# A change to a kernel

A Trainium2 kernel in raw Bass. Each change is traced through the code before it is run; then its result is given, and at the end why.

## The inputs

From the reference program:

~~~python
D_MODEL = 1024
BATCH = 1
SEQ = 256
DEPTH = 1
DEC_BATCH = 8
DEC_SEQ = 1
PAST_LEN = 2048
PAGE_SIZE = 128
CONV_DIM = D_MODEL
CONV_W = 3
HEAD_DIM = 64
N_HEADS = D_MODEL // HEAD_DIM
N_KV = max(N_HEADS // 8, 1)
GROUP = N_HEADS // N_KV
WINDOW = 128
ATTN_BLOCK = 128
ATTN_SCALE = HEAD_DIM ** -0.5
N_BUCKETS = 32
MAX_DISTANCE = 128
NEG_INF = -1e30
N_EXPERTS = 32
TOP_K = 4
D_EXPERT = D_MODEL
SWIGLU_ALPHA = 1.702
SWIGLU_LIMIT = 7.0
MOE_BLOCK = 128
EPS = 1e-5
IN_SPLITS = (CONV_DIM, CONV_DIM, CONV_DIM, N_HEADS * HEAD_DIM, N_KV * HEAD_DIM, N_KV * HEAD_DIM, D_MODEL, D_MODEL)
IN_DIM = sum(IN_SPLITS)
kernel_name = 'hybrid_shortconv_swa_moe_step'
_drawn_inputs = setup_inputs
def setup_inputs(seed: int = 0) -> dict:
    key = jax.random.key(seed)
    ks = jax.random.split(key, 24)
    def nrm(k, shape, s):
        return jax.random.normal(k, shape, jnp.float32) * s
    win_buf = min(WINDOW, PAST_LEN)
    return {
        'x_prompt': nrm(ks[0], (BATCH, SEQ, D_MODEL), 1.0),
        'x_sample': nrm(ks[1], (DEC_BATCH, DEC_SEQ, D_MODEL), 1.0),
        'state_conv': nrm(ks[2], (DEPTH, DEC_BATCH, CONV_W - 1, CONV_DIM), 1.0),
        'cache_k_win': nrm(ks[3], (DEPTH, DEC_BATCH, win_buf, N_KV, HEAD_DIM), 1.0),
        'cache_v_win': nrm(ks[4], (DEPTH, DEC_BATCH, win_buf, N_KV, HEAD_DIM), 1.0),
        'rel_bias': nrm(ks[5], (N_BUCKETS, N_HEADS), 0.5),
        'attn_norm_w': 1.0 + nrm(ks[6], (DEPTH, D_MODEL), 0.01),
        'w_in': nrm(ks[7], (DEPTH, D_MODEL, IN_DIM), D_MODEL ** -0.5),
        'conv_w': nrm(ks[8], (DEPTH, CONV_W, CONV_DIM), CONV_W ** -0.5),
        'q_norm_w': 1.0 + nrm(ks[9], (DEPTH, HEAD_DIM), 0.01),
        'k_norm_w': 1.0 + nrm(ks[10], (DEPTH, HEAD_DIM), 0.01),
        'sinks': nrm(ks[11], (DEPTH, N_HEADS), 0.5),
        'w_out': nrm(ks[12], (DEPTH, D_MODEL, D_MODEL), D_MODEL ** -0.5),
        'ffn_norm_w': 1.0 + nrm(ks[13], (DEPTH, D_MODEL), 0.01),
        'w_router': nrm(ks[14], (DEPTH, D_MODEL, N_EXPERTS), D_MODEL ** -0.5),
        'b_router': nrm(ks[15], (DEPTH, N_EXPERTS), 0.01),
        'w_up': nrm(ks[16], (DEPTH, N_EXPERTS, D_MODEL, 2 * D_EXPERT), D_MODEL ** -0.5),
        'b_up': nrm(ks[17], (DEPTH, N_EXPERTS, 2 * D_EXPERT), 0.01),
        'w_down': nrm(ks[18], (DEPTH, N_EXPERTS, D_EXPERT, D_MODEL), D_EXPERT ** -0.5),
        'b_down': nrm(ks[19], (DEPTH, N_EXPERTS, D_MODEL), 0.01),
    }
def setup_inputs(seed=0):
    import zlib
    import numpy as np
    out = dict(_drawn_inputs(seed))
    spreads = {}
    factors = {'q_norm_w': 8.0,
     'k_norm_w': 4.485,
     'sinks': 41.36,
     'b_up': 8.0,
     'b_down': 8.0,
     'b_router': 2.928}
    for name, (base, spread) in spreads.items():
        noise = np.random.default_rng([zlib.crc32(name.encode()), seed]).standard_normal(out[name].shape)
        drawn = base * np.exp(spread * noise) if base else spread * noise
        out[name] = __import__('jax').numpy.asarray(drawn.astype(out[name].dtype))
    for name, factor in factors.items():
        out[name] = (out[name] * factor).astype(out[name].dtype)
    return out
~~~

## The kernel

This version passes the check below. Parts that the changes do not touch are left out, as marked.

~~~python
from contextlib import ExitStack
import numpy as np
import concourse.bass as bass
from concourse import mybir
from concourse.alu_op_type import AluOpType as ALU
F32 = mybir.dt.float32
BF16 = mybir.dt.bfloat16
I32 = mybir.dt.int32
ACT = mybir.ActivationFunctionType
AX = mybir.AxisListType
D = 1024
SEQ, DEC = 256, 8
NT = SEQ + DEC
KT = D // 128
HD, NKV, GROUP = 64, 2, 8
NH = NKV * GROUP
WIN = 128
NBUCKET, MAXDIST = 32, 128
NE, TOPK = 32, 4
FF = 1024
EPS = 1e-5
NEG = -1e30
ALPHA, LIMIT = 1.702, 7.0
TOK = [(0, 128), (128, 128), (256, DEC)]
CAP = 64
# ... lines 26 to 28 left out
SLOT = 4096
# ... lines 30 to 51 left out
C_ID, C_BLK, C_TRI, C_ONE, C_IOTA, C_BUCKET, C_SEL, C_HEAD, C_N = 0, 128, 256, 384, 512, 577, 705, 739, 867
# ... lines 53 to 75 left out
    for c, (kind, half) in enumerate(groups):
# ... lines 77 to 82 left out
def plan():
    after = {n: [] for n in range(len(TILES))}
# ... lines 85 to 94 left out
    after[9].append(("cache_cols", 1))
    for u in range(len(UNITS)):
# ... lines 97 to 110 stand in the diff
    return steps
STEPS = plan()
COLS_FIRST = next(a for what, a in STEPS if what == "h_cols")
# ... lines 114 to 125 stand in the diff
PAIR_FILLS = 10
REGATHER = 4
OUTPUTS = [(0, 0), (1, 0), (0, 1), (1, 1)]
BY_ACT = ("cg", "gc", "ga")
# ... lines 130 to 136 stand in the diff
    def next(self):
        self.n = self.n + 1
        return self.n
def build(nc, x_prompt, x_sample, state_conv, cache_k, cache_v, rel_bias, attn_norm_w, w_in, conv_w, q_norm_w,
          k_norm_w, sinks, w_out, ffn_norm_w, w_router, b_router, w_up, b_up, w_down, b_down, consts,
          y_prompt, y_sample, conv_prompt, k_prompt, v_prompt, conv_sample, k_sample, v_sample):
    with ExitStack() as ctx:
        def sb(name, shape, dt=F32):
            return ctx.enter_context(nc.sbuf_tensor(name, shape, dt))
        def sem(name):
            return ctx.enter_context(nc.semaphore(name))
        ring = sb("ring", [128, SLOTS, SLOT])
        x = sb("x", [128, 3, D])
        hn = sb("hn", [128, 3, D])
        cst = sb("cst", [128, C_N])
        rows = sb("rows", [128, 128])
        cols = sb("cols", [128, V_N])
        rb = sb("rb", [NBUCKET, NH])
# ... lines 155 to 168 left out
        stat = sb("stat", [128, 64])
# ... lines 170 to 180 left out
        hT = one.take(KT * NT).rearrange("p (k n) -> p k n", k=KT)
# ... lines 182 to 186 left out
        qT = one.take(KT * NT).rearrange("p (k n) -> p k n", k=KT)
# ... lines 188 to 191 left out
        k_cache = ya.rearrange("p k n -> p (k n)")[:, 0:1024].rearrange("p (b f) -> p b f", b=DEC)
        v_cache = hn_flat[:, 1024:2048].rearrange("p (b f) -> p b f", b=DEC)
        k_cacheT = hn_flat[:, 2048:3072].rearrange("p (b s) -> p b s", b=DEC)
# ... lines 195 to 197 left out
        sprobT = sb("sprobT", [128, 128])
        xrow = conv_row
        xsT = hn[:, 2, :].rearrange("p (k s) -> p k s", k=KT)
# ... lines 201 to 218 left out
        sel = two.take(64).bitcast(BF16).rearrange("p (e s) -> p e s", e=2)
        NPOS = PASSES * NE + 2
        pick = late[:, 0:384].rearrange("p (m e s) -> p m e s", m=3, e=2)
# ... lines 222 to 224 left out
        s_parts = tmp[:].rearrange("p a n -> p (a n)")[:, 0:D // 2].bitcast(BF16)
# ... lines 226 to 228 left out
        s_pick = stab[:, 0:CAP].bitcast(BF16).rearrange("p (e s) -> p e s", e=2)
        lg = sb("lg", [128, 3, NE])
        mask = sb("mask", [128, 3, NE], BF16)
        count_w = sb("count_w", [128, 2, 128], BF16)
# ... lines 233 to 237 left out
        zeros = table.rearrange("p h s -> p (h s)")[:, 0:256].bitcast(BF16)
# ... lines 239 to 241 left out
        pA = ctx.enter_context(nc.psum_tensor("pA", [128, 2048], F32))
        pB = ctx.enter_context(nc.psum_tensor("pB", [128, 2, 512], F32))
        pM = ctx.enter_context(nc.psum_tensor("pM", [128, 2, 512], F32))
        rev_dram = nc.dram_tensor("rev_scratch", (NH, 3 * WIN), F32, kind="Internal")
# ... lines 246 to 251 stand in the diff
        ring_free = sem("ring_free")
        last_full = sem("last_full")
# ... lines 254 to 257 left out
        misc_full = sem("misc_full")
        misc_free = sem("misc_free")
# ... lines 260 to 264 left out
        norm_sq = sem("norm_sq")
        norm_in = sem("norm_in")
        norm_rt = sem("norm_rt")
# ... lines 268 to 273 stand in the diff
        sink_col_loaded = sem("sink_col_loaded")
        sq_ready = sem("sq_ready")
# ... lines 276 to 279 left out
        k_cache_loaded = sem("k_cache_loaded")
# ... lines 281 to 305 left out
        pick_ready = sem("pick_ready")
        s_pick_ready = sem("s_pick_ready")
# ... lines 308 to 313 stand in the diff
        gpick_ready = sem("gpick_ready")
        sel_ready = sem("sel_ready")
# ... lines 316 to 323 left out
        y_ready_dve = sem("y_ready_dve")
# ... lines 325 to 330 stand in the diff
            if c == 0:
# ... lines 332 to 342 left out
        def _(sp):
            sp.dma_start(x[:, 0, :], x_prompt[0, 0:128, :]).then_inc(x_loaded[0], 16)
            sp.dma_start(x[0:DEC, 2, :], x_sample.rearrange("b t d -> (b t) d")).then_inc(x_loaded[2], 16)
# ... lines 346 to 352 stand in the diff
                if c < W_IN_CHUNKS:
# ... lines 354 to 359 left out
                for dst, src in parts:
                    sp.dma_start(dst, src).then_inc(ring_full[c % SLOTS], 16)
# ... lines 362 to 369 left out
            def pair(pairs2, odd, i, last=False):
                for j in range(PAIR_CHUNKS):
# ... lines 372 to 374 left out
                    if last and j == PAIR_CHUNKS - 1:
                        half = SLOT // 2
# ... lines 377 to 404 left out
            def store(fills):
# ... lines 406 to 410 left out
                sp.dma_start(y_sample.rearrange("b t d -> (b t) d"), xs_row).then_inc(final_stored, 16)
            store(PRE_FILLS + PAIR_FILLS * (PAIRS - 1) + 1)
            sp.wait_ge(flag_ready, 1)
            over = sp.value_load(flag[0:1, 0:1], min_val=0, max_val=1)
            sp.wait_ge(final_stored, 80)
            with sp.If(over > 0):
# ... lines 417 to 420 left out
                store(PRE_FILLS + PAIR_FILLS * PAIRS * PASSES - 5)
                sp.wait_ge(final_stored, 160)
        @block.gpsimd
# ... lines 424 to 432 stand in the diff
                           ffn_norm_w.rearrange("(j p r) -> p j r", p=128, r=UP_ROWS)).then_inc(fnorm_loaded, 16)
            pool.wait_ge(rev_stored, 16)
            def load_table(t0):
                for kv in range(NKV):
                    h0 = kv * GROUP + t0
                    src = bass.AP(rev_dram, h0 * 3 * WIN, [[1, 128], [3 * WIN, 4], [1, 2 * WIN]])
                    pool.dma_start(table[:, 4 * kv:4 * kv + 4, :], src).then_inc(table_loaded, 16)
            load_table(0)
            pool.wait_ge(misc_free, FILL["h_cols", 0])
            pool.dma_start(v_cache, cache_v.rearrange("b s h d -> s b (h d)")).then_inc(v_cache_loaded, 16)
            pool.dma_start(conv_sample[0, :, 0, :], state_conv[:, 1, :]).then_inc(stored, 16)
            pool.dma_start(k_sample[0, :, 0:WIN - 1].rearrange("b s h d -> b (s h d)"),
                           cache_k[:, 1:WIN].rearrange("b s h d -> b (s h d)")).then_inc(stored, 16)
# ... lines 446 to 452 left out
            pool.wait_ge(misc_free, FILL["k_rows", 0])
# ... lines 454 to 457 left out
            pool.wait_ge(misc_free, FILL["conv_rows", 1])
            pool.dma_start(conv_prompt[0, 0], conv_row[0:2, :]).then_inc(stored, 16)
            pool.dma_start(conv_sample[0, :, 1, :], conv_row[2:2 + DEC, :]).then_inc(stored, 16)
            pool.wait_ge(misc_free, FILL["values", 3])
# ... lines 462 to 464 left out
            pool.wait_ge(stored, 16 * 8)
# ... lines 466 to 475 stand in the diff
            nc.scalar.activation(hn[:, 0, :], x[:, 0, :], ACT.Square, accum_out=stat[:, 0:1]).then_inc(norm_sq, 1)
            act.wait_ge(norm_in, 1)
            nc.scalar.activation(stat[:, 4:6], stat[:, 4:6], ACT.Sqrt).then_inc(norm_rt, 1)
            act.wait_ge(norm_inv, 1)
            nc.scalar.activation(hn[:, 1, :], x[:, 1, :], ACT.Copy, scale=stat[:, 9:10]).then_inc(h1_ready, 1)
            act.wait_ge(x_loaded[2], 16)
            nc.scalar.activation(hn[0:DEC, 2, :], x[0:DEC, 2, :], ACT.Square,
# ... lines 483 to 488 stand in the diff
                              bass.AP(sinks.tensor, sinks.offset + kv * GROUP, [[0, 128], [1, GROUP]])).then_inc(sink_loaded, 16)
            sigs = 0
            for what, a in STEPS:
                if what == "square_in":
                    act.wait_ge(tile_free_dve, 1 if a == 0 else a + 2)
                    if a >= 2:
                        act.wait_ge(misc_free, FILL["square", a - 2])
                    src = kT if a == 0 else qT[:, a - 1, :]
                    nc.scalar.activation(tmp[:, a % 2, :], src, ACT.Square).then_inc(sq_ready, 1)
                elif what == "qknorm":
                    act.wait_ge(misc_free, FILL["square", a])
# ... lines 500 to 548 left out
            for what, a in BRANCH:
                if what == "out":
                    a, half = a
# ... lines 552 to 558 left out
                    if h == 1:
                        ins.then_inc(norm_sq, 1)
                elif what == "rms":
                    r = TOK[a][1]
                    norms += 1
                    act.wait_ge(norm_in, 2 + norms)
                    nc.scalar.activation(stat[0:r, 8 + a:9 + a], stat[0:r, 8 + a:9 + a], ACT.Sqrt).then_inc(norm_rt, 1)
                    act.wait_ge(rms_ready, norms)
                    nc.scalar.activation(hn[0:r, a, :], x[0:r, a, :], ACT.Copy,
                                         scale=stat[0:r, 12 + a:13 + a]).then_inc(hn_ready, 1)
            for n, a in enumerate((2, 0, 1)):
                r = TOK[a][1]
# ... lines 571 to 576 stand in the diff
                    nc.scalar.activation(sig[:, e, :], glu[:, e, :], ACT.Sigmoid, scale=ALPHA).then_inc(sig_ready, 1)
                    if e == 0:
                        act.wait_ge(aT_full, 2 * g + 1)
                        nc.scalar.activation(aT[:, 0].rearrange("p r s -> p (r s)"), pA[:, 0:512], ACT.Copy).then_inc(aT_ready, 1)
                act.wait_ge(aT_full, 2 * g + 2)
                nc.scalar.activation(aT[:, 1].rearrange("p r s -> p (r s)"), pA[:, 1024:1536], ACT.Copy).then_inc(aT_ready, 1)
# ... lines 583 to 586 left out
                nc.scalar.activation(y_pair[64:128, 0:512], pB[0:64, 1, :], ACT.Copy).then_inc(y_ready, 1)
# ... lines 588 to 596 left out
        def _(dve):
            V = nc.vector
            step = Count(dve_step)
            def link(ins):
                ins.then_inc(dve_step, 1)
                dve.wait_ge(dve_step, step.next())
            misc = Count(misc_full)
            def misc_bank():
                n = misc.next()
                dve.wait_ge(misc_full, n)
                return pM[:, (n - 1) % 2, :]
            V.memset(zeros, 0.0).then_inc(warm_ready, 1)
# ... lines 609 to 615 left out
            link(V.scalar_tensor_tensor(out=hn[:, 1, :], in0=x[:, 1, :], scalar=1.0, in1=x[:, 1, :],
                                        op0=ALU.mult, op1=ALU.mult, accum_out=stat[:, 1:2]))
            dve.wait_ge(norm_sq, 1)
            V.tensor_scalar(stat[:, 4:6], stat[:, 0:2], 1.0 / D, EPS, ALU.mult, ALU.add).then_inc(norm_in, 1)
            dve.wait_ge(norm_rt, 1)
# ... lines 621 to 631 stand in the diff
                src = misc_bank()[:, 0:nk * r].rearrange("p (k n) -> p k n", k=nk)
                dst = hT[:, k0:k0 + nk, t0:t0 + r]
                if scale is None:
# ... lines 635 to 638 left out
            for what, a in STEPS:
                if what == "vectors":
                    V.tensor_copy(cols[:], misc_bank()[:, 0:V_N]).then_inc(misc_free, 1)
# ... lines 642 to 644 left out
                    V.tensor_copy(rev_down, rev_sb[:, 2 * WIN - 2:WIN - 2:-1]).then_inc(misc_free, 1)
                elif what == "h_cols":
# ... lines 647 to 652 stand in the diff
                    if kind in ("k", "q", "v"):
                        dve.wait_ge(tile_full, a + 1)
                        dst = {"k": kT, "v": vT, "q": qT[:, t, :]}[kind]
                        V.tensor_copy(dst, src).then_inc(tile_free_dve, 1)
                        if kind == "v":
                            dve.wait_ge(tile_free_dve, DVE_TILES[a] + 1)
                            V.tensor_copy(vR, vT[:, 0:SEQ][:, ::-1]).then_inc(v_turned, 1)
                    elif kind == "xin":
                        dve.wait_ge(tile_full, a + 1)
                        dve.wait_ge(tile_free_act, ACT_TILES[a])
                        V.tensor_tensor(cx[:, t, 2:], src, cx[:, t, 2:], ALU.mult).then_inc(tile_free_dve, 1)
# ... lines 664 to 761 left out
                elif what == "values":
                    q, t0 = UNITS[a]
                    b = misc_bank()
                    dst = ya[:].rearrange("p (kv j) n -> p kv j n", kv=NKV)
# ... lines 766 to 772 stand in the diff
                    dve.wait_ge(v_last_stored, 16)
                    V.scalar_tensor_tensor(out=sprob[:], in0=b[:, 0:128], scalar=HD ** -0.5, in1=stab[:],
                                           op0=ALU.mult, op1=ALU.add).then_inc(misc_free, 1)
# ... lines 776 to 779 left out
                    V.tensor_tensor(stat[:, 50:51], stat[:, 48:49], ssink[:], ALU.add).then_inc(sexp_in, 1)
                elif what == "s_norm":
# ... lines 782 to 784 left out
                    V.tensor_scalar(sprob[:], sprob[:], stat[:, 51:52], None, ALU.mult).then_inc(sprob_ready, 1)
# ... lines 786 to 801 left out
            V.tensor_copy(count_w[:].rearrange("p a n -> p (a n)"), cst[:, C_TRI:C_TRI + 256])
            dve.wait_ge(wr_loaded, 32)
            for k in range(KT):
                ins = V.tensor_scalar(w_router_sb[:, k, :], w_router_sb[:, k, :],
                                      cols[:, V_FNORM + k:V_FNORM + k + 1], None, ALU.mult)
            ins.then_inc(wr_ready, 1)
            def s_picks(place):
                iota = cst[0:96, C_IOTA:C_IOTA + CAP].unsqueeze(1)
                return V.tensor_tensor(s_pick[0:96], iota.to_broadcast([96, 2, CAP]),
                                       place.unsqueeze(2).to_broadcast([96, 2, CAP]), ALU.is_equal)
            fulls = norms = 0
            for what, a in BRANCH:
                if what == "out":
                    a, half = a
# ... lines 816 to 843 left out
                elif what == "s_split":
# ... lines 845 to 850 left out
                    link(V.tensor_copy(s_parts[0:DEC], h_s))
                    link(V.tensor_tensor(r_s, h_s, s_parts[0:DEC], ALU.subtract))
                    link(V.tensor_copy(p_s, r_s))
                    V.tensor_copy(s_parts[32:32 + DEC], p_s)
                    link(V.tensor_tensor(r_s, r_s, p_s, ALU.subtract))
                    V.tensor_copy(s_parts[64:64 + DEC], r_s).then_inc(s_parts_ready, 1)
                elif what == "count":
                    b = misc_bank()
                    if a == 0:
                        V.scalar_tensor_tensor(out=t32[0:DEC, 2, :], in0=b[0:DEC, NE:2 * NE], scalar=1.0,
                                               in1=mask[0:DEC, 2, :], op0=ALU.add, op1=ALU.mult)
                    V.scalar_tensor_tensor(out=t32[:, a, :], in0=b[:, 0:NE], scalar=1.0, in1=mask[:, a, :],
                                           op0=ALU.add, op1=ALU.mult).then_inc(misc_free, 1)
                    dve.wait_ge(misc_free, misc.n)
                    if a == 0:
                        place = t32[:, 0, 0:2].unsqueeze(2).to_broadcast([128, 2, CAP])
                        V.tensor_tensor(pick[:, 0], cst[:, C_IOTA + 1:C_IOTA + 1 + CAP].unsqueeze(1)
                                        .to_broadcast([128, 2, CAP]), place, ALU.is_equal).then_inc(first_pick, 1)
# ... lines 869 to 872 left out
                elif what == "logits":
# ... lines 874 to 891 left out
                    V.tensor_tensor(c, c, e, ALU.add).then_inc(mask_ready, 1)
                    V.tensor_scalar(stat[rows_, 52 + a:53 + a], top8[rows_, a, 0:1], -1.0, None,
                                    ALU.mult).then_inc(ex_in, 1)
            dve.wait_ge(first_pick, 1)
            iota = cst[:, C_IOTA + 1:C_IOTA + 1 + CAP].unsqueeze(1)
            V.tensor_tensor(pick[:, 1], iota.to_broadcast([128, 2, CAP]),
                            t32[:, 1, 0:2].unsqueeze(2).to_broadcast([128, 2, CAP]), ALU.is_equal).then_inc(first_pick, 1)
            fw = fnorm[:].unsqueeze(2).to_broadcast([128, KT, 128])
            def gathered(half, b):
                return V.tensor_copy(xrow[:, 512 * half:512 * half + 512], b)
# ... lines 902 to 913 stand in the diff
                                       place.unsqueeze(3).to_broadcast([128, 3, 2, CAP]), ALU.is_equal)
            def select(i):
                return V.tensor_copy(sel[0:96], cst[0:96, C_SEL:C_SEL + NE + 2][:, bass.ds(i * 2, 2)].unsqueeze(2)
                                     .to_broadcast([96, 2, CAP])).then_inc(sel_ready, 1)
            select(0)
            V.tensor_tensor(pick[:, 2], iota.to_broadcast([128, 2, CAP]),
                            t32[:, 2, 0:2].unsqueeze(2).to_broadcast([128, 2, CAP]), ALU.is_equal).then_inc(pick_ready, 1)
            V.memset(pos[:, :, PASSES * NE:], -1.0)
            V.tensor_scalar(pos[:, :, 0:NE], t32[:], -1.0, None, ALU.add)
            for n, a in enumerate((2, 0, 1)):
                rows_ = slice(0, TOK[a][1])
# ... lines 925 to 931 left out
            for q in range(1, PASSES):
                V.tensor_scalar(pos[:, :, q * NE:(q + 1) * NE], t32[:], -1.0 - CAP * q, None, ALU.add)
                for j in range(3):
# ... lines 935 to 941 stand in the diff
            assert misc0 == PRE_FILLS, misc0
# ... lines 943 to 947 left out
                def link(ins):
                    nonlocal n
                    n += 1
                    ins.then_inc(dve_step, 1)
                    dve.wait_ge(dve_step, base + n)
# ... lines 953 to 1012 left out
        def _(pe):
            fills = Count(misc_full)
            def misc_bank():
                if fills.n >= 2:
                    pe.wait_ge(misc_free, fills.n - 1)
                return pM[:, (fills.next() - 1) % 2, :]
            def matmul(out, w, m, start=True, stop=True):
                return pe.matmul(out, w, m, start=start, stop=stop, skip_group_check=True)
            def tr(out, src):
                return pe.transpose(out, src, ident[0:src.shape[0], 0:src.shape[0]])
            def columns(n, src, b):
# ... lines 1024 to 1026 left out
                mms[-1].then_inc(misc_full, 1)
                return mms[0]
            def keep_busy(w, m, n):
# ... lines 1030 to 1049 stand in the diff
                    if j == 0:
                        pe.wait_ge(ring_full[c % SLOTS], filled(c))
                    if a == 0:
                        pe.wait_ge(misc_free, FILL["h_cols", 0])
# ... lines 1054 to 1132 left out
                elif what == "values":
# ... lines 1134 to 1136 left out
                    for kv in range(NKV):
                        for b in range(q + 1):
                            for odd in range(2):
                                mm = matmul(o[HD * odd:HD * odd + HD, 256 * kv:256 * kv + 256],
                                            v_row[:, b + 1 - q, HD * kv:HD * kv + HD],
                                            probT[:, b, 4 * kv + odd:4 * kv + 4:2, :],
# ... lines 1143 to 1153 stand in the diff
                    tr(b[:, 0:128], sprobT[:]).then_inc(misc_full, 1)
                elif what == "s_turn":
                    b = misc_bank()
                    pe.wait_ge(sprob_ready, 1)
                    tr(b[:, 0:128], sprob[:]).then_inc(misc_full, 1)
                elif what == "s_values":
                    b = misc_bank()
                    pe.wait_ge(misc_free, fills.n - 1)
# ... lines 1162 to 1171 left out
                elif what == "conv_rows":
# ... lines 1173 to 1176 left out
                    mm.then_inc(misc_full, 1)
            pe.wait_ge(probT_ready, len(UNITS))
            pe.wait_ge(tile_free_act, ACT_TILES[len(TILES)])
            def out_part(a, n, k0, k1):
                w = ring[:, (W_IN_CHUNKS + n) % SLOTS, :].rearrange("p (k n) -> p k n", k=KT)
                t0, r = TOK[a]
                o = 1024 * a + 512 * n
# ... lines 1184 to 1192 stand in the diff
                    t0, r = TOK[a]
                    w = [ring[:, (W_IN_CHUNKS + h) % SLOTS, :].rearrange("p (k n) -> p k n", k=KT) for h in range(2)]
# ... lines 1195 to 1213 left out
                elif what == "x_cols":
# ... lines 1215 to 1217 left out
                    if a in (2, 4):
                        mm.then_inc(ring_free, 1)
# ... lines 1220 to 1243 stand in the diff
                    if a == 0:
                        pe.wait_ge(mask_ready, 2)
                        matmul(b[0:DEC, NE:2 * NE], count_w[0:DEC, 0, 0:DEC], mask[0:DEC, 2, :])
                    else:
                        pe.wait_ge(mask_ready, 3)
                    matmul(b[:, 0:NE], count_w[0:DEC, 1, :], mask[0:DEC, 2, :], stop=False)
                    if a == 1:
                        matmul(b[:, 0:NE], count_w[:, 1, :], mask[:, 0, :], start=False, stop=False)
# ... lines 1252 to 1263 stand in the diff
                    matmul(b[:], pick[:, m].rearrange("p e s -> p (e s)"), hn[:, m, f], start=(m == 0), stop=False)
                matmul(b[:], s_pick[0:96].rearrange("p e s -> p (e s)"),
                       s_parts[0:96, f], start=False).then_inc(misc_full, 1)
            def x_turn(b, half):
                for k in range(4 * half, 4 * half + 4):
                    f = 256 * (k // 2)
# ... lines 1270 to 1281 stand in the diff
                    pe.wait_ge(misc_free, PAIR_FILLS * g + (misc0 + k - 1))
                    return pM[:, (misc0 + k) % 2, :]
# ... lines 1284 to 1294 left out
                def up(e):
                    def add_bias(n):
                        for a in range(2):
                            o = 1024 * a + 512 * n
                            mm = matmul(out(a, n), sel[0:96, e, :], bias_up[0:96, o:o + 512], start=False, stop=(n == 1))
                        return mm
# ... lines 1301 to 1311 stand in the diff
                            for a in range(2):
                                o = 2048 * (k % UP_ROWS) + 1024 * a + 512 * n
                                mm = matmul(out(a, n), xsT[:, k, 64 * e:64 * e + 64], w[:, o:o + 512],
# ... lines 1315 to 1317 left out
                        if k == UP_ROWS - 1:
                            pe.wait_ge(sel_ready, g + 1)
# ... lines 1320 to 1327 left out
                def down(e):
# ... lines 1329 to 1341 left out
                    for a in range(2):
                        mm = matmul(pB[64 * a:64 * a + 64, e, :], sel[0:96, e, :], bias_down[0:96, 512 * a:512 * a + 512],
# ... lines 1344 to 1349 stand in the diff
                if not last:
# ... lines 1351 to 1359 left out
                mm.then_inc(misc_full, 1)
# ... lines 1361 to 1421 left out
~~~

## The check

Each version is built for the chip and then run in the instruction-level simulator with its race detector on. The run must end, and the outputs must be finite and agree with the reference within bounds. A version can fail by a data race, a semaphore race, a deadlock, NaN or inf, wrong values, a read of memory that it has not written, or a refusal by the build. The simulator fills memory that was never written with NaN and refuses most reads of bytes that still belong to an earlier tile.

## Change 1, to the kernel above

~~~diff
--- before.py
+++ after.py
@@ -97,14 +97,14 @@
         n = 13 + 7 * u
         for d, what in ((0, "scores"), (1, "bias"), (2, "exp"), (3, "norm"), (5, "turn"), (6, "values")):
             after[n + d].append((what, u))
-    for n, what, part in ((14, "s_scores", 0), (15, "s_scores", 1), (16, "s_bias", 0), (18, "s_norm", 0),
+    for n, what, part in ((15, "s_scores", 0), (16, "s_bias", 0), (18, "s_norm", 0),
                           (21, "s_turn", 0), (24, "s_values", 0), (31, "s_values", 1)):
         after[n].append((what, part))
     after[34].append(("conv_rows", 0))
     after[36].append(("conv_rows", 1))
     for n in range(SPLITS):
         after[42 + n].append(("split", n))
-    steps = [("vectors", 0), ("bias_table", 0)] + [("h_cols", n) for n in (1, 2, 3, 4, 0)]
+    steps = [("vectors", 0)] + [("h_cols", n) for n in (1, 2, 3, 4, 0)] + [("bias_table", 0)]
     for n in range(len(TILES)):
         steps.append(("tile", n))
         steps += after[n]
@@ -114,12 +114,12 @@
 COLS = [(2, 0, 8), (0, 0, 4), (0, 4, 4), (1, 0, 4), (1, 4, 4)]
 BRANCH = [("out", (2, 0)), ("out", (0, 0)), ("x_cols", 0), ("rms", 2), ("out", (0, 1)), ("x_cols", 1), ("logits", 2),
           ("s_split", 0), ("out", (1, 0)), ("x_cols", 2), ("rms", 0), ("part", (0, 3)), ("x_cols", 3), ("logits", 0),
-          ("part", (3, 6)), ("count", 0), ("part", (6, KT)), ("out", (1, 1)), ("x_cols", 4), ("rms", 1),
-          ("logits", 1), ("gather", 1), ("count", 1)]
+          ("part", (3, 6)), ("count", 0), ("part", (6, KT)), ("out", (1, 1)), ("ahead", 1), ("x_cols", 4),
+          ("rms", 1), ("logits", 1), ("gather", 1), ("count", 1)]
 FILLS_OF = {"tile": 0, "square_in": 0, "split": 0, "qknorm": 0, "scores": 0, "bias": 0, "exp": 0, "norm": 0, "turn": 0, "s_norm": 0, "out": 0, "rms": 0,
-            "s_split": 0, "part": 0, "gather": 0}
+            "s_split": 0, "part": 0, "ahead": 0, "gather": 0, "s_scores": 2}
 FILL, _n = {}, 0
-for _s in STEPS + BRANCH + [("x_turn", 0), ("x_turn", 1)]:
+for _s in STEPS + BRANCH + [("x_turn", n) for n in range(4)]:
     _n += FILLS_OF.get(_s[0], 1)
     FILL[_s] = _n
 PRE_FILLS = _n
@@ -130,7 +130,7 @@
 ACT_TILES = [sum(t[0] in BY_ACT for t in TILES[:n]) for n in range(len(TILES) + 1)]
 DVE_TILES = [sum(t[0] not in BY_ACT for t in TILES[:n]) for n in range(len(TILES) + 1)]
 XIN_END = [18, 34]
-VECS = 6
+VECS = 5
 class Count:
     def __init__(self, sem, base=0):
         self.sem, self.n = sem, base
@@ -246,6 +246,7 @@
         x_loaded = [sem(f"x_loaded{m}") for m in range(3)]
         consts_loaded = sem("consts_loaded")
         vecs_loaded = sem("vecs_loaded")
+        rb_loaded = sem("rb_loaded")
         fnorm_loaded = sem("fnorm_loaded")
         sink_loaded = sem("sink_loaded")
         ring_full = [sem(f"ring_full{s}") for s in range(KEPT)]
@@ -268,6 +269,7 @@
         norm_inv = sem("norm_inv")
         h_ready = sem("h_ready")
         h1_ready = sem("h1_ready")
+        h2_ready = sem("h2_ready")
         x_added = sem("x_added")
         rms_ready = sem("rms_ready")
         hn_ready = sem("hn_ready")
@@ -308,6 +310,7 @@
         first_pick = sem("first_pick")
         first_full = sem("first_full")
         first_rows = sem("first_rows")
+        first_rows_act = sem("first_rows_act")
         total_full = sem("total_full")
         flag_ready = sem("flag_ready")
         s_parts_ready = sem("s_parts_ready")
@@ -325,6 +328,8 @@
         stored = sem("stored")
         final_stored = sem("final_stored")
         w_router_sb = sb("w_router_sb", [128, KT, NE])
+        def first_xs(n):
+            return pB[:, n // 2, 256 * (n % 2):256 * (n % 2) + 256]
         block = ctx.enter_context(nc.Block())
         def w_in_chunk(c):
             w = w_in.rearrange("(k p) n -> p k n", p=128)
@@ -346,7 +351,7 @@
             for row, src in ((V_QN, q_norm_w), (V_KN, k_norm_w)):
                 sp.dma_start(rows[row:row + 1, :].rearrange("a (h d) -> a h d", h=2),
                              bass.AP(src.tensor, src.offset, [[0, 1], [0, 2], [1, HD]])).then_inc(vecs_loaded, 16)
-            sp.dma_start(rb[:], rel_bias).then_inc(vecs_loaded, 16)
+            sp.dma_start(rb[:], rel_bias).then_inc(rb_loaded, 16)
             for c in range(FIRST_CHUNKS):
                 if c >= SLOTS:
                     sp.wait_ge(ring_free, c - SLOTS + 1)
@@ -424,9 +429,9 @@
         def _(pool):
             pool.dma_start(conv_row[0:2 * DEC, :],
                            state_conv.rearrange("b j d -> (b j) d")).then_inc(state_loaded, 16)
-            pool.dma_start(k_cache, cache_k.rearrange("b s h d -> s b (h d)")).then_inc(k_cache_loaded, 16)
             pool.wait_ge(misc_free, FILL["bias_table", 0])
             pool.dma_start(rev_dram[:, :], rev_sb).then_inc(rev_stored, 16)
+            pool.dma_start(k_cache, cache_k.rearrange("b s h d -> s b (h d)")).then_inc(k_cache_loaded, 16)
             pool.dma_start(w_router_sb[:], w_router.rearrange("(k p) e -> p k e", p=128)).then_inc(wr_loaded, 16)
             pool.dma_start(brouter[:], bass.AP(b_router.tensor, b_router.offset, [[0, 128], [1, NE]])).then_inc(wr_loaded, 16)
             pool.dma_start(fnorm[:].rearrange("p (j r) -> p j r", r=UP_ROWS),
@@ -466,10 +471,10 @@
         @block.scalar
         def _(act):
             act.dma_start(x[:, 1, :], x_prompt[0, 128:256, :]).then_inc(x_loaded[1], 16)
-            act.dma_start(cst[:], consts).then_inc(consts_loaded, 16)
             act.dma_start(rows[V_ANORM:V_ANORM + KT, :], attn_norm_w.rearrange("(k p) -> k p", p=128)).then_inc(vecs_loaded, 16)
             act.dma_start(rows[V_FNORM:V_FNORM + KT, :], ffn_norm_w.rearrange("(k p) -> k p", p=128)).then_inc(vecs_loaded, 16)
             act.dma_start(rows[V_CONV:V_CONV + 3 * KT, :], conv_w.rearrange("j (k p) -> (j k) p", p=128)).then_inc(vecs_loaded, 16)
+            act.dma_start(cst[:], consts).then_inc(consts_loaded, 16)
             act.wait_ge(cleared, 1)
             nc.scalar.activation(stat[:, 63:64], stat[:, 62:63], ACT.Sqrt)
             act.wait_ge(x_loaded[0], 16)
@@ -483,6 +488,8 @@
                                  accum_out=stat[0:DEC, 2:3]).then_inc(norm_sq, 1)
             act.wait_ge(norm_in, 2)
             nc.scalar.activation(stat[0:DEC, 6:7], stat[0:DEC, 6:7], ACT.Sqrt).then_inc(norm_rt, 1)
+            act.wait_ge(norm_inv, 2)
+            nc.scalar.activation(hn[0:DEC, 2, :], x[0:DEC, 2, :], ACT.Copy, scale=stat[0:DEC, 10:11]).then_inc(h2_ready, 1)
             act.dma_start(sink_col[:], sinks.rearrange("(h a) -> h a", a=1)).then_inc(sink_col_loaded, 16)
             for kv in range(NKV):
                 act.dma_start(sink[:, kv, :],
@@ -571,6 +578,10 @@
                 act.wait_ge(ex_in, n + 1)
                 nc.scalar.activation(gate[0:r, a, :], lg[0:r, a, :], ACT.Exp,
                                      bias=stat[0:r, 52 + a:53 + a]).then_inc(ex_out, 1)
+            for n in (1, 3):
+                act.wait_ge(first_full, n + 1)
+                f = slice(256 * n, 256 * n + 256)
+                nc.scalar.activation(xrow[:, f], first_xs(n), ACT.Copy).then_inc(first_rows_act, 1)
             def pair(g, i):
                 for e in range(2):
                     act.wait_ge(glu_ready, 2 * g + (e + 1))
@@ -621,11 +632,6 @@
             V.reciprocal(stat[:, 8:10], stat[:, 4:6]).then_inc(norm_inv, 1)
             dve.wait_ge(norm_inv, 1)
             V.tensor_scalar(hn[:, 0, :], x[:, 0, :], stat[:, 8:9], None, ALU.mult).then_inc(h_ready, 1)
-            dve.wait_ge(norm_sq, 2)
-            V.tensor_scalar(stat[0:DEC, 6:7], stat[0:DEC, 2:3], 1.0 / D, EPS, ALU.mult, ALU.add).then_inc(norm_in, 1)
-            dve.wait_ge(norm_rt, 2)
-            link(V.reciprocal(stat[0:DEC, 10:11], stat[0:DEC, 6:7]))
-            V.tensor_scalar(hn[0:DEC, 2, :], x[0:DEC, 2, :], stat[0:DEC, 10:11], None, ALU.mult).then_inc(h_ready, 1)
             def columns(n, scale):
                 m, k0, nk = COLS[n]
                 t0, r = TOK[m]
@@ -647,6 +653,13 @@
                     if a == COLS_FIRST:
                         dve.wait_ge(misc_free, 1)
                     columns(a, V_ANORM).then_inc(misc_free, 1)
+                    if a == 2:
+                        dve.wait_ge(norm_sq, 2)
+                        V.tensor_scalar(stat[0:DEC, 6:7], stat[0:DEC, 2:3], 1.0 / D, EPS, ALU.mult,
+                                        ALU.add).then_inc(norm_in, 1)
+                    elif a == 3:
+                        dve.wait_ge(norm_rt, 2)
+                        V.reciprocal(stat[0:DEC, 10:11], stat[0:DEC, 6:7]).then_inc(norm_inv, 1)
                 elif what == "tile":
                     kind, _, _, t = TILES[a]
                     src = pB[:, a % 2, 0:NT]
@@ -766,7 +779,8 @@
                     V.tensor_copy(dst[:, :, t0 // 2:t0 // 2 + 2, 128 * q:128 * q + 128],
                                   b.rearrange("p (kv j n) -> p kv j n", kv=NKV, j=2)).then_inc(misc_free, 1)
                 elif what == "s_scores":
-                    V.tensor_copy(sprobT[:, 64 * a:64 * a + 64], misc_bank()[:, 0:64]).then_inc(misc_free, 1)
+                    for kv in range(NKV):
+                        V.tensor_copy(sprobT[:, 64 * kv:64 * kv + 64], misc_bank()[:, 0:64]).then_inc(misc_free, 1)
                 elif what == "s_bias":
                     b = misc_bank()
                     dve.wait_ge(misc_free, FILL["sample_table", 0])
@@ -902,12 +916,15 @@
             def x_turned(half, b):
                 return V.tensor_tensor(xsT[:, 4 * half:4 * half + 4, :], b.rearrange("p (k s) -> p k s", k=4),
                                        fw[:, 4 * half:4 * half + 4, :], ALU.mult)
-            for half in range(2):
-                dve.wait_ge(first_full, half + 1)
-                gathered(half, pA[:, 512 * half:512 * half + 512]).then_inc(first_rows, 1)
-            dve.wait_ge(fnorm_loaded, 16)
-            for half in range(2):
-                x_turned(half, misc_bank()).then_inc(misc_free, 1)
+            for n in (0, 2):
+                dve.wait_ge(first_full, n + 1)
+                f = slice(256 * n, 256 * n + 256)
+                V.tensor_copy(xrow[:, f], first_xs(n)).then_inc(first_rows, 1)
+                if n == 0:
+                    dve.wait_ge(fnorm_loaded, 16)
+                for k in (n, n + 1):
+                    V.tensor_tensor(xsT[:, 2 * k:2 * k + 2, :], misc_bank()[:, 0:256].rearrange("p (k s) -> p k s", k=2),
+                                    fw[:, 2 * k:2 * k + 2, :], ALU.mult).then_inc(misc_free, 1)
             def picks(place, first):
                 iota = cst[:, C_IOTA + first:C_IOTA + first + CAP].unsqueeze(1).unsqueeze(1)
                 return V.tensor_tensor(pick, iota.to_broadcast([128, 3, 2, CAP]),
@@ -935,7 +952,7 @@
                     V.tensor_scalar(s_pos[32 * j:32 * j + DEC, q * NE:(q + 1) * NE], t32[0:DEC, 2, :], -1.0 - CAP * q, None,
                                     ALU.add)
             dve.wait_ge(total_full, 1)
-            link(V.tensor_reduce(stat[:, 60:61], pB[:, 1, 0:NE], AX.X, ALU.max))
+            link(V.tensor_reduce(stat[:, 60:61], pA[:, 1024:1024 + NE], AX.X, ALU.max))
             link(V.tensor_scalar(flag_f32[:], stat[0:1, 60:61], float(CAP), None, ALU.is_gt))
             V.tensor_copy(flag[0:1, 0:1], flag_f32[:]).then_inc(flag_ready, 1)
             misc0 = misc.n
@@ -1030,20 +1047,18 @@
                 for _ in range(n):
                     matmul(pB[:, 0, 0:m.shape[1]], w, m)
             pe.wait_ge(warm_ready, 1)
-            keep_busy(zeros[:, 0:128], zeros, 17)
+            keep_busy(zeros[:, 0:128], zeros, 24)
             pe.wait_ge(consts_loaded, 16)
             pe.wait_ge(vecs_loaded, 16 * VECS)
             for what, a in STEPS:
                 if what == "vectors":
                     tr(misc_bank()[:, 0:V_N], rows[0:V_N, :]).then_inc(misc_full, 1)
                 elif what == "bias_table":
+                    pe.wait_ge(rb_loaded, 16)
                     matmul(misc_bank()[0:NH, 0:128], rb[:], cst[0:NBUCKET, C_BUCKET:C_BUCKET + 128]).then_inc(misc_full, 1)
                 elif what == "h_cols":
                     b = misc_bank()
-                    if COLS[a][0] == 1:
-                        pe.wait_ge(h1_ready, 1)
-                    else:
-                        pe.wait_ge(h_ready, 1 if COLS[a][0] == 0 else 2)
+                    pe.wait_ge((h_ready, h1_ready, h2_ready)[COLS[a][0]], 1)
                     columns(a, hn, b)
                 elif what == "tile":
                     kind, c, j, t = TILES[a]
@@ -1143,11 +1158,13 @@
                                             start=(b == 0), stop=(b == q))
                     mm.then_inc(misc_full, 1)
                 elif what == "s_scores":
-                    b = misc_bank()
-                    s = slice(HD * a, HD * a + HD)
+                    banks = [misc_bank() for kv in range(NKV)]
                     for n in range(DEC):
-                        mm = matmul(b[:, 8 * n:8 * n + 8], k_cacheT[s, n, :], qT[s, :, SEQ + n])
-                    mm.then_inc(misc_full, 1)
+                        for kv in range(NKV):
+                            s = slice(HD * kv, HD * kv + HD)
+                            mm = matmul(banks[kv][:, 8 * n:8 * n + 8], k_cacheT[s, n, :], qT[s, :, SEQ + n])
+                            if n == DEC - 1:
+                                mm.then_inc(misc_full, 1)
                 elif what == "s_bias":
                     b = misc_bank()
                     pe.wait_ge(misc_free, fills.n - 1)
@@ -1184,9 +1201,8 @@
                 for k in range(k0, k1):
                     mm = matmul(pA[:, o:o + 512], yc[:, k, t0:t0 + r], w[:, k], start=(k == 0), stop=(k == KT - 1))
                 return mm
-            def first_gather(m, h):
-                return matmul(pA[:, 512 * h:512 * h + 512], pick[:, m].rearrange("p e s -> p (e s)"),
-                              hn[:, m, 512 * h:512 * h + 512], start=(m == 0), stop=(m == 1))
+            def first_gather(h):
+                return matmul(pB[:, h, :], pick[:, 0].rearrange("p e s -> p (e s)"), hn[:, 0, 512 * h:512 * h + 512], stop=False)
             for what, a in BRANCH:
                 if what == "out":
                     a, n = a
@@ -1220,24 +1236,28 @@
                     if a == 4:
                         pe.wait_ge(first_pick, 1)
                         pe.wait_ge(hn_ready, 2)
-                        first_gather(0, 0)
+                        first_gather(0)
+                elif what == "ahead":
+                    b = pM[:, (fills.n + 1) % 2, :]
+                    pe.wait_ge(misc_free, fills.n)
+                    pe.wait_ge(misc_free, FILL["x_cols", 3])
+                    for k in range(4):
+                        matmul(b[:, 0:NE], hT[:, k, 128:256], w_router_sb[:, k, :], start=(k == 0), stop=False)
                 elif what == "logits":
                     b = misc_bank()
                     t0, r = TOK[a]
-                    pe.wait_ge(misc_free, FILL["x_cols", {2: 0, 0: 2, 1: 3}[a]])
+                    pe.wait_ge(misc_free, FILL["x_cols", {2: 0, 0: 2, 1: 4}[a]])
                     pe.wait_ge(wr_ready, 1)
-                    for k in range(KT):
-                        if a == 1 and k == 4:
-                            pe.wait_ge(misc_free, FILL["x_cols", 4])
+                    for k in range(4 if a == 1 else 0, KT):
                         mm = matmul(b[0:r, 0:NE], hT[:, k, t0:t0 + r], w_router_sb[:, k, :],
                                     start=(k == 0), stop=(k == KT - 1))
                     mm.then_inc(misc_full, 1)
                 elif what == "gather":
-                    first_gather(0, 1)
+                    first_gather(1)
                     pe.wait_ge(s_parts_ready, 1)
                     pe.wait_ge(s_pick_ready, 1)
                     for h in range(2):
-                        matmul(pA[:, 512 * h:512 * h + 512], s_pick[0:96].rearrange("p e s -> p (e s)"),
+                        matmul(pB[:, h, :], s_pick[0:96].rearrange("p e s -> p (e s)"),
                                s_parts[0:96, 512 * h:512 * h + 512], start=False, stop=False)
                 elif what == "count":
                     b = misc_bank()
@@ -1252,12 +1272,25 @@
                     matmul(b[:, 0:NE], count_w[:, 0, :], mask[:, a, :], start=False).then_inc(misc_full, 1)
             for m in (2, 0, 1):
                 rs = TOK[m][1]
-                mm = matmul(pB[:, 1, 0:NE], count_w[0:rs, 1, :], mask[0:rs, m, :], start=(m == 2), stop=(m == 1))
+                mm = matmul(pA[:, 1024:1024 + NE], count_w[0:rs, 1, :], mask[0:rs, m, :], start=(m == 2), stop=(m == 1))
             mm.then_inc(total_full, 1)
             pe.wait_ge(first_pick, 2)
             pe.wait_ge(hn_ready, 3)
-            for h in range(2):
-                first_gather(1, h).then_inc(first_full, 1)
+            def first_turn(n):
+                b = misc_bank()
+                if n % 2:
+                    pe.wait_ge(first_rows_act, n // 2 + 1)
+                else:
+                    pe.wait_ge(first_rows, n // 2 + 1)
+                for k in range(2):
+                    mm = tr(b[:, 128 * k:128 * k + 128], xrow[:, 256 * n + k:256 * n + 256:2])
+                mm.then_inc(misc_full, 1)
+            for n in range(4):
+                matmul(first_xs(n), pick[:, 1].rearrange("p e s -> p (e s)"), hn[:, 1, 256 * n:256 * n + 256],
+                       start=False).then_inc(first_full, 1)
+                if n:
+                    if n < 3:
+                        first_turn(n - 1)
             def gather(b, half):
                 f = slice(512 * half, 512 * half + 512)
                 for m in range(2):
@@ -1270,12 +1303,7 @@
                     o = 128 * (k % 4)
                     mm = tr(b[:, o:o + 128], xrow[:, f + k % 2:f + 256:2])
                 mm.then_inc(misc_full, 1)
-            for half in range(2):
-                b = misc_bank()
-                pe.wait_ge(first_rows, half + 1)
-                x_turn(b, half)
-            misc0 = fills.n
-            assert misc0 == PRE_FILLS, misc0
+            misc0 = PRE_FILLS
             pe.wait_ge(bias_cast, SPLITS)
             def pair(g, pairs2, odd, first=False, last=False):
                 def bank(k):
@@ -1301,11 +1329,13 @@
                     def out(a, n):
                         return pA[64 * a:64 * a + 64, 1024 * e + 512 * n:1024 * e + 512 * n + 512]
                     for k in range(KT):
-                        if e == 0 and k % 4 == 0:
-                            if first:
-                                pe.wait_ge(misc_free, FILL["x_turn", k // 4])
-                            else:
-                                pe.wait_ge(misc_free, PAIR_FILLS * g + (misc0 - PAIR_FILLS + 4 + k // 4))
+                        if first and e == 0 and k % 2 == 0:
+                            if k == 2:
+                                first_turn(2)
+                                first_turn(3)
+                            pe.wait_ge(misc_free, FILL["x_turn", k // 2])
+                        if not first and e == 0 and k % 4 == 0:
+                            pe.wait_ge(misc_free, PAIR_FILLS * g + (misc0 - PAIR_FILLS + 4 + k // 4))
                         if k % UP_ROWS == 0:
                             w, in_ring = chunk(4 * e + k // UP_ROWS)
                         for n in range(2):
@@ -1344,6 +1374,9 @@
                                     start=False)
                     mm.then_inc(down_done, 1)
                 up(0)
+                if first:
+                    assert fills.n == PRE_FILLS, fills.n
+                    pe.wait_ge(flag_ready, 1)
                 up(1)
                 act_turn(0)
                 k = 0
~~~

### Trace

1. The diff in order:
- `plan()`: `s_scores` becomes one step after tile 15; `bias_table` moves behind the five `h_cols`.
- BRANCH gains `("ahead", 1)`; FILLS_OF gives `s_scores` 2 fills and `ahead` 0; four `x_turn` fills replace two.
- `VECS` 6 to 5, with new `rb_loaded`; new `h2_ready`, `first_rows_act`; `first_xs(n)` names 256 columns of pB bank `n // 2`.
- Pool: the `k_cache` load is issued after the `rev_dram` store. ACT: the `cst` load goes last, and ACT scales hn tile 2.
- ACT: copies of `first_xs(1)` and `first_xs(3)` to `xrow`.
- DVE: tile 2's norm moves inside `h_cols`; `s_scores` drains two banks; `first_xs(0)` and `first_xs(2)` go to `xrow`; the total is reduced from pA column 1024.
- PE: 24 warm matmuls, an rb wait, `h_cols` waits by tile, two-bank scores, the first gather in pB, `ahead`, total in pA, quarter gathers and turns, a `flag_ready` wait before `up(1)`.

2. Loads. Do five increments make up `16 * VECS`? Three on ACT (`V_ANORM`, `V_FNORM`, `V_CONV`) and two on SP (`V_QN`, `V_KN`) give 80 = 16 × 5. `rb` is read only by the `bias_table` matmul, behind `pe.wait_ge(rb_loaded, 16)`. The `cst` reader keeps `consts_loaded`. These counts agree.

3. Tile 2's norm. Can PE and DVE wait on each other? PE fills h_cols 1, 2, 3, 4, 0. DVE drains 1 and 2, waits `norm_sq` 2 (ACT's Square of tile 2 follows its hn tile 1 scale), and raises `norm_in` to 2. ACT takes Sqrt and raises `norm_rt` to 2. DVE drains 3, takes the reciprocal and raises `norm_inv` to 2. ACT then writes hn tile 2 and `h2_ready`. Only fill h_cols 0 needs that, and DVE has only column 4 left to drain. No cycle arises. Each stat value crosses engines behind its own semaphore.

4. `k_cache`. It is now behind FILL `bias_table`, which DVE releases right after h_cols. `cache_cols` at tile 9 still has its loaded semaphore declared; its wait is in a left-out line. The move only delays the load, and nothing in `bias_table` depends on it.

5. Scores. `banks = [misc_bank() for kv in range(NKV)]` takes fills F+1 and F+2; their waits are misc_free ≥ F−1 and ≥ F, both for earlier fills. At n = 7, kv 0 increments and then kv 1, so DVE receives both in order. DVE writes sprobT 0:64 and 64:128. Then `s_bias` waits `fills.n - 1`, which covers both releases. The two row groups write different PSUM banks.

6. `ahead`. Let F fills precede it. `b` is bank (F+1) % 2. Fill F+1 (`x_cols` 4) takes bank F % 2, and fill F+2 (`logits` 1) takes bank (F+1) % 2, the same as `b`. The wait misc_free ≥ F releases fill F, the former occupant. FILL `x_cols` 3 covers hT k 0 to 3. `wr_ready` was already waited by `logits` 2 on the same queue. `logits` 1 starts at k = 4 with start False, after FILL `x_cols` 4, so the sums continue.

7. Total in pA bank 2. DVE reads `pA[:, 1024:1024 + NE]` and later raises `flag_ready`. `up(1)` writes pA columns from 1024, and `pe.wait_ge(flag_ready, 1)` stands before it. `up(0)` writes banks 0 and 1 only. The earlier out (1, 0) use of bank 2 is behind the `x_cols` and hn chain for tile 1. The later reuse is closed by the new wait.

8. Turns. Does the fill order hold? The PE loop issues gather 0, gather 1, turn 0, gather 2, turn 1, gather 3; turns 2 and 3 come at k == 2 of `up(0)`. Turn 0 needs `first_rows` 1; turn 1 needs `first_rows_act` 1; turn 2 needs `first_rows` 2, which DVE raises after draining turns 0 and 1; turn 3 needs `first_rows_act` 2. DVE drains four fills in order. PRE_FILLS counts four. No deadlock.

9. The gather into pB. `first_gather(0)` starts bank 0 with start True at x_cols 4, and `first_gather(1)` starts bank 1. s_pick and pick 1 follow with start False over the same columns, so the sums are whole. Values are sound.

10. Who touches pB bank 0 while the quarters finish? The writer is
`matmul(first_xs(n), ..., start=False).then_inc(first_full, 1)`.
`first_xs(0)` is bank 0 columns 0:256, and `first_xs(1)` is bank 0 columns 256:512. For n = 0, `if n:` is false, so the next PE instruction is the n = 1 matmul with no wait. Meanwhile DVE passes `dve.wait_ge(first_full, n + 1)` at value 1 and issues `V.tensor_copy(xrow[:, f], first_xs(n))`. Could a line order that copy and the n = 1 matmul? The first PE wait on `first_rows` is in `first_turn(0)`, after the n = 1 matmul. None lies between. The bytes differ, but bank and all four quadrants are shared.

11. The same bank from ACT. At first_full 2, ACT copies `first_xs(1)`, bank 0. DVE's copy of `first_xs(0)` began at first_full 1, and ACT has no wait on `first_rows`. Two readers of one bank are unordered.

12. Bank 1. After n = 2, PE runs `first_turn(1)`, which waits `first_rows_act` 1, and then the n = 3 matmul. DVE reads `first_xs(2)` from first_full 3 on; PE's next `first_rows` 2 wait is in turn 2, after the n = 3 matmul. ACT then reads `first_xs(3)`, likewise unordered with DVE's copy. The replaced code finished one whole bank (`pA[:, 512 * half:...]`) before each increment and let only DVE read it, so this sharing is new.

13. What rule applies? The Trainium skill's page on PSUM states that two engines on one bank × 32-partition quadrant at once collide, even at disjoint columns, reads against reads included, and that the guard must be by bank and quadrant rather than address. All 128 partitions are used here, so no quadrant separates the pairs.

14. Weighing. Counts, fills, accumulation and waits in steps 2 to 9 close. Steps 10 to 12 leave unordered PE-write/DVE-read and DVE/ACT pairs on pB banks 0 and 1, with the n = 1 matmul issued just as DVE is released. The expected first failure is a PSUM bank conflict reported by the race detector. The remaining doubt is whether that check judges by bank or by bytes.

Verdict before the run: it fails with a data race (chance of passing: 25 in 100).

### Result

The version failed with a data race.

~~~text
PsumBankConflict: PSUM bank conflict (core 0): DVE READ(pB) and the earlier PE WRITE(pB) both use PSUM bank 4, partitions 0-31, and nothing orders them: the earlier instruction is PE instruction #820 and engine DVE is only synchronized with PE instructions through #819.
Prior Instruction I-2973 :  PE Matmult out=[dt.float32@pB_set+256:[[1024, 128], [1, 256]]] in=[dt.float32@hn_set+1280:[[3072, 128], [1, 256]], dt.float32@x_set+2176:[[3072, 128], [1, 128]]] start_tensor_calc=False stop_tensor_calc=True tile_size=(128, 128) tile_position=(0, 0)  update:S[first_full]++1
Current Instruction I-1596 : DVE TensorCopy wait:S[first_full]>=1 out=[dt.float32@conv_row_set:[[1024, 128], [1, 256]]] in=[dt.float32@pB_set:[[1024, 128], [1, 256]]]  update:S[first_rows]++1
~~~

## Trying a fix

Step 10 found this. PE instruction #820 is the n = 1 matmul into pB+256; DVE's copy of `first_xs(0)` from pB, released by first_full>=1, is ordered only through #819. Both use bank 4. Steps 11 and 12 name the same slip for ACT and the other pB bank.

~~~diff
--- before.py
+++ after.py
@@ -330,5 +330,5 @@
         w_router_sb = sb("w_router_sb", [128, KT, NE])
         def first_xs(n):
-            return pB[:, n // 2, 256 * (n % 2):256 * (n % 2) + 256]
+            return pB[:, n % 2, 256 * (n // 2):256 * (n // 2) + 256]
         block = ctx.enter_context(nc.Block())
         def w_in_chunk(c):
@@ -1203,5 +1203,6 @@
                 return mm
             def first_gather(h):
-                return matmul(pB[:, h, :], pick[:, 0].rearrange("p e s -> p (e s)"), hn[:, 0, 512 * h:512 * h + 512], stop=False)
+                return matmul(pB[:, h, :], pick[:, 0].rearrange("p e s -> p (e s)"),
+                              hn[:, 0, :].rearrange("p (j n) -> p j n", j=2)[:, :, 256 * h:256 * h + 256], stop=False)
             for what, a in BRANCH:
                 if what == "out":
@@ -1259,5 +1260,6 @@
                     for h in range(2):
                         matmul(pB[:, h, :], s_pick[0:96].rearrange("p e s -> p (e s)"),
-                               s_parts[0:96, 512 * h:512 * h + 512], start=False, stop=False)
+                               s_parts[0:96].rearrange("p (j n) -> p j n", j=2)[:, :, 256 * h:256 * h + 256],
+                               start=False, stop=False)
                 elif what == "count":
                     b = misc_bank()
~~~

Quarters 0 and 2 now share the bank only DVE reads, quarters 1 and 3 the one only ACT reads. `first_turn(0)` waits `first_rows` before matmul 2, and `first_turn(1)` waits `first_rows_act` before matmul 3. Both earlier gathers take the matching columns, so the sums stay whole, and no count changes. The new risk is the strided moving operand, which the `values` matmul already uses with a flat output. A hidden fault in left-out lines remains possible. Chance of passing: 87 in 100.

The patched version deadlocked.

~~~text
DeadlockException: Deadlock detected!
simulate(): machine quiescent with 17 timeline(s) still parked — deadlock:
  core 0 I-120: parked on SemWait { wait: SyncWait { sync_type: semaphore, id: 116, ant_name: Some("ring_free"), wait_mode: sem_ge_imm, wait_value: Some(17), wait_reg: None }, receive_overhead_ns: 0 }
  core 0 I-1605: parked on SemWait { wait: SyncWait { sync_type: semaphore, id: 123, ant_name: Some("misc_full"), wait_mode: sem_ge_imm, wait_value: Some(47), wait_reg: None }, receive_overhead_ns: 7 }
  core 0 I-1607: parked on DeviceAcquire { device: Engine { engine: DVE, component: WAIT_STAGE }, role: OTHER, parts: DeviceParts { mask: 65535, mode: 0 } }
  core 0 I-1608: parked on DeviceAcquire { device: Engine { engine: DVE, component: WAIT_STAGE }, role: OTHER, parts: DeviceParts { mask: 65535, mode: 0 } }
[cut]
~~~

### A second try, on top of the first

The bank conflict is gone; a deadlock it hid now shows. The first patch moved no wait that closes this cycle. Counting from I-1596, DVE's I-1605 waiting for misc_full 47 is likely the drain of turn 2, with turn 3 and `select(0)` behind it; the message is cut before PE. PE issues turn 2 in `up(0)` at `k == 2`. `UP_ROWS` is likely 2, since `4 * e + k // UP_ROWS` gives four chunks for eight k. So at k = 1 PE stands at `pe.wait_ge(sel_ready, g + 1)`, and DVE first raises `sel_ready` in `select(0)`, after draining turns 2 and 3. SP's ring_free 17 likely waits behind PE. The line `if k == 2:` set it off. Turns 2 and 3 must precede that wait; moving them to k = 1 keeps k = 0 ahead and leaves when `sel` is written alone.

~~~diff
--- before.py
+++ after.py
@@ -1332,8 +1332,8 @@
                         return pA[64 * a:64 * a + 64, 1024 * e + 512 * n:1024 * e + 512 * n + 512]
                     for k in range(KT):
+                        if first and e == 0 and k == 1:
+                            first_turn(2)
+                            first_turn(3)
                         if first and e == 0 and k % 2 == 0:
-                            if k == 2:
-                                first_turn(2)
-                                first_turn(3)
                             pe.wait_ge(misc_free, FILL["x_turn", k // 2])
                         if not first and e == 0 and k % 4 == 0:
~~~

Turns 2 and 3 need only `first_rows` 2, `first_rows_act` 2 and the releases of turns 0 and 1, none of which needs `sel_ready`. DVE can then drain both and run `select(0)`, which frees PE. The fill order and the count at `assert fills.n == PRE_FILLS` stay. The later `flag_ready` wait before `up(1)` is untested, and left-out DVE lines before the flag, or a hidden race in the pair phase, are the remaining risk. Chance of passing: 86 in 100.

The patched version passed the check.

The run confirms that both faults are cured in the simulator; the patched version was not run on a chip. The patches add no wait. Turns 2 and 3 now come before the matmuls of k = 1, while those of k = 0 still precede them; the rest of the change stays. The message is cut before PE, so that PE stood at the `sel_ready` wait is inferred from the printed lines; the pass after moving only the turns bears it out. That SP waits behind PE and which DVE instruction I-1605 is were guesses at left-out lines, which the pass does not test separately.

## Why change 1 failed

The rule is on the Trainium skill's PSUM page: two engines must not use one bank and quadrant unordered, even at disjoint columns. Before the change each `first_full` increment stood for a finished bank, and only DVE read the two banks.

A chip is at risk too when the two accesses overlap in time: for a TensorE write against a VectorE read that page reports a collision error and mostly wrong data for the reader.

The second fault has its own rule: an engine must not wait for a signal that another engine raises only after consuming work which the first has yet to issue. DVE raises `sel_ready` in `select(0)`, behind its drains of all four turns, and PE needs it for the bias at `k == UP_ROWS - 1`. Before the change PE issued both `x_turn` fills of the first pair ahead of `pair`, so that wait found its signal on the way.

The trace in hindsight. Step 10 decided the first failure, with exactly the reported pair. The result settles step 14's doubt: the detector judges by bank. The further pairs of steps 11 and 12 follow from the printed lines but were not run to a report; the patched version has none of them, since each of the two banks has one reader and the next write waits for its copy.

Step 8 found no deadlock because it followed `first_rows`, `first_rows_act` and the fills, and left out the `sel_ready` wait that stands between k = 0 and turn 2. Its "No deadlock" was false, and so was step 14 where it said that the waits of steps 2 to 9 close. The race had stopped the run before that point. Step 4 leaned on a left-out wait for the `k_cache` load, which the verdict did not need.

To carry over. When a PSUM result is cut into pieces with one semaphore increment each, check that pieces released separately, or read by different engines, either do not share a bank and quadrant or have their accesses by different engines ordered; disjoint columns do not separate them. When a fill is issued later, check every wait that it now stands behind, `sel_ready` here, against what its consumer raises only after draining it.
